# A change to a kernel

A Trainium2 kernel in raw Bass. Each change is traced through the code before it is run; then its result is given, and at the end why.

## The inputs

From the reference program:

~~~python
D_MODEL = 1024
BATCH = 1
SEQ = 256
DEPTH = 1
DEC_BATCH = 8
DEC_SEQ = 1
PAST_LEN = 1024
PAGE_SIZE = 128
R_HEADS = 4
R_DK = 128
R_DV = 256
R_CHUNK = 128
A_HEADS = 8
A_DH = 128
MOBA_BLOCK = 256
MOBA_TOPK = 3
Q_CHUNK = 64
ROPE_THETA = 10000.0
N_GROUPS = 4
EXPERTS_PER_GROUP = 8
N_EXPERTS = N_GROUPS * EXPERTS_PER_GROUP
D_EXPERT = 256
TOP_K_INNER = 2
EPS = 1e-6
R_QK_W = R_HEADS * R_DK
R_V_W = R_HEADS * R_DV
A_W = A_HEADS * A_DH
D_IN = 2 * R_QK_W + 2 * R_V_W + 3 * A_W + 2 * D_MODEL
kernel_name = 'retention_moba_hier_moe_step'
_drawn_inputs = setup_inputs
def setup_inputs(seed: int = 0) -> dict:
    key = jax.random.key(seed)
    ks = jax.random.split(key, 20)
    n_pages = PAST_LEN // PAGE_SIZE
    n_used = DEC_BATCH * n_pages
    n_pool = (n_used * 5 + 3) // 4
    perm = jax.random.permutation(ks[0], n_pool)
    page_table = perm[:n_used].reshape(DEC_BATCH, n_pages).astype(jnp.int32)
    f32 = jnp.float32
    nrm = lambda k, shape, s: jax.random.normal(k, shape, f32) * s
    return {
        'x_prompt': nrm(ks[1], (BATCH, SEQ, D_MODEL), 1.0),
        'x_sample': nrm(ks[2], (DEC_BATCH, DEC_SEQ, D_MODEL), 1.0),
        'cache_k': nrm(ks[3], (DEPTH, n_pool, PAGE_SIZE, A_HEADS, A_DH), 1.0),
        'cache_v': nrm(ks[4], (DEPTH, n_pool, PAGE_SIZE, A_HEADS, A_DH), 1.0),
        'state_ret': nrm(ks[5], (DEPTH, DEC_BATCH, R_HEADS, R_DK, R_DV), 0.1),
        'page_table': page_table,
        'norm_mix': 1.0 + nrm(ks[6], (DEPTH, D_MODEL), 0.02),
        'w_in': nrm(ks[7], (DEPTH, D_MODEL, D_IN), D_MODEL ** -0.5),
        'w_ret_o': nrm(ks[8], (DEPTH, R_V_W, D_MODEL), R_V_W ** -0.5),
        'w_att_o': nrm(ks[9], (DEPTH, A_W, D_MODEL), A_W ** -0.5),
        'w_o': nrm(ks[10], (DEPTH, D_MODEL, D_MODEL), D_MODEL ** -0.5),
        'norm_ffn': 1.0 + nrm(ks[11], (DEPTH, D_MODEL), 0.02),
        'w_router_group': nrm(ks[12], (DEPTH, D_MODEL, N_GROUPS), D_MODEL ** -0.5),
        'b_router_group': nrm(ks[13], (DEPTH, N_GROUPS), 0.01),
        'w_router_expert': nrm(ks[14], (DEPTH, D_MODEL, N_GROUPS, EXPERTS_PER_GROUP), D_MODEL ** -0.5),
        'b_router_expert': nrm(ks[15], (DEPTH, N_GROUPS, EXPERTS_PER_GROUP), 0.01),
        'w_gate': nrm(ks[16], (DEPTH, N_EXPERTS, D_MODEL, D_EXPERT), D_MODEL ** -0.5),
        'w_up': nrm(ks[17], (DEPTH, N_EXPERTS, D_MODEL, D_EXPERT), D_MODEL ** -0.5),
        'w_down': nrm(ks[18], (DEPTH, N_EXPERTS, D_EXPERT, D_MODEL), D_EXPERT ** -0.5),
        'norm_final': 1.0 + nrm(ks[19], (D_MODEL,), 0.02),
    }
def setup_inputs(seed=0):
    import zlib
    import numpy as np
    out = dict(_drawn_inputs(seed))
    spreads = {}
    factors = {'b_router_group': 8.0, 'b_router_expert': 5.99, 'norm_final': 2.826}
    for name, (base, spread) in spreads.items():
        noise = np.random.default_rng([zlib.crc32(name.encode()), seed]).standard_normal(out[name].shape)
        drawn = base * np.exp(spread * noise) if base else spread * noise
        out[name] = __import__('jax').numpy.asarray(drawn.astype(out[name].dtype))
    for name, factor in factors.items():
        out[name] = (out[name] * factor).astype(out[name].dtype)
    return out
~~~

## The kernel

This version passes the check below. Parts that the changes do not touch are left out, as marked.

~~~python
from contextlib import ExitStack
import numpy as np
import concourse.bass as bass
from concourse import mybir
from concourse.alu_op_type import AluOpType as ALU
ACT = mybir.ActivationFunctionType
AX = mybir.AxisListType
F32 = mybir.dt.float32
I32 = mybir.dt.int32
P = 128
DM = 1024
KT = DM // P
S = 256
NB = 8
T = S + NB
RH, RDV = 4, 256
AH, DH = 8, 128
PAST = 1024
NPG = PAST // P
NPOOL = 80
G, EPG = 4, 8
NE = G * EPG
DE = 256
FB = DE // P
CAP = 64
XT = (2 * T) // (CAP + 1)
NT = NE + XT
BIG = 1.0e30
EPS = 1e-6
TOPK = 3
ROWS = (P, P, NB)
_WIDTHS = [("ident", P), ("ones", P), ("upper", P), ("causal", 3 * P), ("rmask", RH * P), ("rdec", RH * P),
# ... lines 33 to 39 left out
CW = _at
def shape_constants():
    c = np.zeros((P, CW), np.float32)
    def put(name, value, rows=P):
        a, b = COL[name]
        c[:rows, a:b] = np.asarray(value, np.float32).reshape(-1, b - a)
# ... lines 46 to 54 left out
    put("rdec", np.tile(np.exp(ld[:, None] * (i + 1)).reshape(1, -1), (P, 1)))
# ... lines 56 to 64 left out
    put("edge", np.tile(CAP * np.arange(NT + 1), (P, 1)))
    put("slot", np.tile(np.arange(CAP), (P, 1)))
    put("first", np.tile(CAP * np.arange(NE), (P, 1)))
    put("gidx", np.tile(np.arange(G), (P, 1)))
    put("eidx", np.tile(np.arange(EPG), (P, 1)))
    put("tok", i[:, None] + P * np.arange(3)[None, :])
    put("tile", np.tile(np.arange(XT), (P, 1)))
    put("diag", np.tile(np.eye(NB).reshape(1, -1), (P, 1)))
    put("own", np.tile(np.eye(AH), (NB, 1)), NB * AH)
    n, m = np.meshgrid(np.arange(4), np.arange(4), indexing="ij")
    put("before", np.tile((m < n).reshape(1, -1), (P, 1)))
    put("after", np.tile((m > n).reshape(1, -1), (P, 1)))
    put("spread", np.repeat(np.eye(NB), AH, 1), NB)
    return c
LD = [float(np.log(1.0 - 2.0 ** (-5.0 - h))) for h in range(RH)]
ZR = 1024
RING = 6
UC = 256
N_IN = 8192 // UC
N_ATT, N_RET, N_GATE = 12, 12, 8
N_O = DM // UC
N_V = NB * NPG // 2
U_RETO = N_IN
U_V = U_RETO + N_O
U_ATTO = U_V + N_V
U_WO = U_ATTO + N_O
U_MOE = U_WO + N_O
KRING = 3
N_FIRST = 6
def in_column(n):
    if n < N_ATT:
        return 3072 + UC * n
    if n < N_ATT + N_RET:
        return UC * (n - N_ATT)
    return UC * n
def unit_signals(n):
    return 32 if U_V <= n < U_ATTO else 16
def slot_value(n):
    return sum(unit_signals(k) for k in range(n % RING, n + 1, RING))
def pages_until(n):
    return 0 if n < N_FIRST else (NB * NPG * (n - N_FIRST + 1)) // (N_IN - N_FIRST)
def build(nc, x_prompt, x_sample, cache_k, cache_v, state_ret, page_table, norm_mix, w_in, w_ret_o, w_att_o,
          w_o, norm_ffn, w_rg, b_rg, w_re, b_re, w_gate, w_up, w_down, norm_final, consts,
          y_prompt, y_sample, k_prompt, v_prompt, ret_prompt, k_sample, v_sample, ret_sample):
    ctx = ExitStack()
    with ctx:
        def sb(name, shape, dt=F32):
            return ctx.enter_context(nc.sbuf_tensor(name, shape, dt))
        def pb(name, shape):
            return ctx.enter_context(nc.psum_tensor(name, shape, F32))
        def sem(name):
            return ctx.enter_context(nc.semaphore(name))
        h2_rows = nc.dram_tensor("h2_rows", [T, DM], F32, kind="Internal").ap()
        y_rows = nc.dram_tensor("y_rows", [NT * CAP, DM], F32, kind="Internal").ap()
        ring = [sb(f"ring{i}", [P, 2048]) for i in range(RING)]
        kpage = [sb(f"kpage{i}", [P, DM]) for i in range(KRING)]
        cst = sb("cst", [P, CW])
        gain = sb("gain", [P, DM])
        xs = sb("xs", [P, 3, DM])
        hT = sb("hT", [P, KT, T])
        zatt = sb("zatt", [P, 2, 3072])
        zret = sb("zret", [P, 2, 3072])
        zdec = sb("zdec", [NB, 4096])
        attT = sb("attT", [P, AH, T])
        retT = sb("retT", [P, AH, T])
        zt = [sb(f"zt{i}", [P, T]) for i in range(2)]
        qb = [sb(f"qb{i}", [P, DM]) for i in range(2)]
        junkx = qb[1]
        scores = sb("scores", [P, NPG, NB * AH])
        vnT = sb("vnT", [P, NB * AH])
        sn8 = sb("sn8", [NB, AH])
# ... lines 136 to 140 left out
        st = sb("st", [P, 16])
# ... lines 142 to 149 left out
        wr = sb("wr", [P, KT, G + NE])
        brt = sb("brt", [P, G + NE])
        hnat = zret[:, :, :].rearrange("p a b -> p (a b)")[:, 0:3 * DM].rearrange("p (t d) -> p t d", t=3)
# ... lines 153 to 186 left out
        def small(rows, *dims):
            w = int(np.prod(dims))
            ap = rt[0:rows, r_at[0]:r_at[0] + w]
            r_at[0] += w
            if len(dims) == 2:
                ap = ap.rearrange("p (a b) -> p a b", a=dims[0])
            if len(dims) == 3:
                ap = ap.rearrange("p (a b c) -> p a b c", a=dims[0], b=dims[1])
            return ap
# ... lines 196 to 202 left out
        ge, rem, onA, onB = small(P, NT + 1), small(P, 1), small(P, 6, CAP), small(P, 6, NT)
        xcum, xt2, xexp, xall = small(1, NE), small(1, NE), small(1, XT + 1), small(1, 1)
        assert r_at[0] <= 3584
        zps = [pb(f"zps{i}", [P, 512]) for i in range(2)]
        nps = [pb(f"nps{i}", [P, 512]) for i in range(2)]
        bps = pb("bps", [P, 1024])
        mps = pb("mps", [P, 1024])
        def cc(name, rows=P):
            a, b = COL[name]
            return cst[0:rows, a:b]
        ident, ones, upper = cc("ident"), cc("ones"), cc("upper")
        (s_x, s_gain, s_const, s_tab, s_router_in) = map(sem, ("x_in", "gain_in", "const_in", "page_table_in", "router_in"))
        slot_in = [sem(f"slot_in{i}") for i in range(RING)]
        k_in = [sem(f"k_in{i}") for i in range(KRING)]
        v_used, e_G, page_done, dve, acts = map(sem, ("v_used", "e_G", "page_done", "dve_chain", "act_chain"))
        h_ready, hT_ps, hT_done = map(sem, ("h_ready", "hT_ps", "hT_done"))
        z_ready, zt_done, n_ready, n_done = map(sem, ("z_ready", "zt_done", "n_ready", "n_done"))
        z_free = [sem(f"z_free{i}") for i in range(2)]
        rope_done, pchain = map(sem, ("rope_done", "pool_chain"))
        qb_ps, qb_done = map(sem, ("qb_ps", "qb_done"))
        out_done = sem("out_done")
        a_T, a_Tc, a_S, a_P, a_PT, a_PTc, a_O, a_Oc, a_mx, a_ex, a_sc = map(sem, (
            "a_T", "a_Tc", "a_S", "a_P", "a_PT", "a_PTc", "a_O", "a_Oc", "a_mx", "a_ex", "a_sc"))
        r_T, r_Tc, r_B, r_Bc, r_Bs, r_qd, r_C, r_fin, r_N, r_X, r_Xc, r_sig, r_st = map(sem, (
            "r_T", "r_Tc", "r_B", "r_Bc", "r_Bs", "r_qd", "r_C", "r_fin", "r_N", "r_X", "r_Xc", "r_sig", "r_st"))
        d_T, d_Tc, d_V, d_S, d_O, d_mul, d_sig, d_N, d_X, d_Xc, d_qm = map(sem, (
            "d_T", "d_Tc", "d_V", "d_S", "d_O", "d_mul", "d_sig", "d_N", "d_X", "d_Xc", "d_qm"))
        st_in = [sem(f"st_in{i}") for i in range(2)]
        st_out = [sem(f"st_out{i}") for i in range(2)]
        kd_done = sem("kd_done")
        f_S, f_mx, f_ex, f_P, f_PT, f_PTc, f_att, f_new, f_nT, f_mm = map(sem, (
            "f_S", "f_mx", "f_ex", "f_P", "f_PT", "f_PTc", "f_att", "f_new", "f_nT", "f_mm"))
        m_done, h2_out, pw_zero, f_vo, f_own = map(sem, ("m_done", "h2_out", "pw_zero", "f_vo", "f_own"))
        h2_ready, h2T_ps, h2T_done, t_log, t_oh, t_pos, t_x, t_exp, t_tabs, t_idx, t_lhs, t_e2 = map(sem, (
            "h2_ready", "h2T_ps", "h2T_done", "t_log", "t_oh", "t_pos", "t_x", "t_exp", "t_tabs", "t_idx", "t_lhs", "t_e2"))
        x_in2 = [sem(f"xg_in{i}") for i in range(2)]
        e_T, e_Tc, e_GU, e_sg, e_ac, e_H, e_Hc, e_D, e_Dc = map(sem, (
            "e_T", "e_Tc", "e_GU", "e_sg", "e_ac", "e_H", "e_Hc", "e_D", "e_Dc"))
        y_out = [sem(f"y_out{i}") for i in range(2)]
        y_fill = sem("y_fill")
        o_w, pe_turn, pool_turn = map(sem, ("o_w", "pe_turn", "pool_turn"))
        o_x = sem("o_x")
        fg_in = [sem(f"fg_in{i}") for i in range(2)]
        fy = sem("fy")
        fgain = sem("fgain")
        block = ctx.enter_context(nc.Block())
        @block.sync
        def _(sp):
            sp.dma_start(ptab[:, :], page_table.rearrange("b n -> (b n)").rearrange("(o n) -> o n", o=1)).then_inc(s_tab, 16)
            def slot_free(n):
                old = n - RING
                if old < 0:
                    return
                if old < U_RETO:
                    sp.wait_ge(z_ready, 2 * (old + 1))
                elif old < U_V:
                    sp.wait_ge(z_ready, 2 * (old - U_RETO + 1) + 64)
                elif old < U_ATTO:
                    sp.wait_ge(v_used, old - U_V + 1)
                else:
                    sp.wait_ge(z_ready, 2 * (old - U_ATTO + 1) + 72)
            def unit(n, out, src):
                slot_free(n)
                sp.dma_start(out, src).then_inc(slot_in[n % RING], 16)
            def col_unit(n, w, c, inner):
                src = w.rearrange("(p k) c -> p k c", k=KT) if inner else w.rearrange("(k p) c -> p k c", p=P)
                unit(n, ring[n % RING][:, :].rearrange("p (k c) -> p k c", k=KT), src[:, :, c:c + UC])
            tab_waited = False
            pages = 0
            for n in range(N_IN):
                col_unit(n, w_in[0], in_column(n), True)
                if n >= 3 and not tab_waited:
                    sp.wait_ge(s_tab, 16)
                    tab_waited = True
                while pages < pages_until(n):
                    p = pages
                    if p >= KRING:
                        sp.wait_ge(page_done, p - KRING + 1)
                    pid = sp.value_load(ptab[0:1, p:p + 1], min_val=0, max_val=NPOOL - 1)
                    sp.dma_start(kpage[p % KRING][:, :],
# ... lines 283 to 297 left out
            def expert_unit(k, e):
                s = (U_MOE + k) % RING
                if k % 3 == 2:
                    sp.dma_start(ring[s][:, :].rearrange("p (f n) -> p f n", f=FB),
                                 w_down[0, bass.ds(e, 1)].rearrange("o (f p) n -> p (o f) n", p=P)).then_inc(slot_in[s], 16)
                else:
                    w = w_gate if k % 3 == 0 else w_up
                    sp.dma_start(ring[s][:, :],
                                 w[0, bass.ds(e, 1)].rearrange("o (p k) f -> p (o k f)", k=KT)).then_inc(slot_in[s], 16)
            for k in range(6):
                slot_free(U_MOE + k)
                expert_unit(k, k // 3)
            with sp.Fori(1, NE // 2) as i:
                for k in range(6):
                    sp.wait_ge((e_G, e_GU, e_D)[k % 3], i * 2 + (k // 3 - 1))
                    expert_unit(k, i * 2 + k // 3)
            sp.wait_ge(t_exp, 1)
            extra = sp.value_load(texp_i[0:1, XT:XT + 1], min_val=0, max_val=XT)
            with sp.Fori(0, XT // 2) as j:
                for a in range(2):
                    with sp.If(extra > j * 2 + a):
                        ex = sp.value_load(texp_i[0:1, bass.ds(j * 2 + a, 1)], min_val=0, max_val=NE - 1)
                        for k in range(3):
                            sp.wait_ge((e_G, e_GU, e_D)[k], j * 2 + (NE + a - 1))
                            expert_unit(3 * a + k, ex)
        @block.gpsimd
        def _(pool):
            link_n = [0]
            def link(ins):
                link_n[0] += 1
                ins.then_inc(pchain, 1)
                pool.wait_ge(pchain, link_n[0])
            def rope(z, zd, c, q, cd=0):
                for x, tmp, rows, t0, nt in ((z, rtmp, P, 0, 2), (zd, rtmd, NB, 2, 1)):
                    v = (x[:, 0:2, c:c + 256] if nt == 2 else x[0:NB, c + cd:c + cd + 256].unsqueeze(1))
                    a0, _ = COL["rope"]
                    tab = cst[0:rows, a0 + 256 * t0:a0 + 256 * (t0 + nt)].rearrange("p (t f d) -> p t f d", t=nt, f=4)
                    cos, sin = (tab[:, :, f + (2 if q else 0), :] for f in (0, 1))
                    for h in range(2):
                        x1, x2 = v[:, :, 128 * h:128 * h + 64], v[:, :, 128 * h + 64:128 * h + 128]
                        ta, tb = tmp[0:rows, 0:nt, h, 0:64], tmp[0:rows, 0:nt, h, 64:128]
                        pool.tensor_tensor(ta, x2, sin, ALU.mult)
                        link(pool.tensor_tensor(tb, x1, sin, ALU.mult))
                        pool.tensor_tensor(x1, x1, cos, ALU.mult)
                        link(pool.tensor_tensor(x2, x2, cos, ALU.mult))
                        pool.tensor_tensor(x1, x1, ta, ALU.subtract)
                        link(pool.tensor_tensor(x2, x2, tb, ALU.add))
            for k in range(XT * CAP // S):
                pool.dma_start(y_rows[NE * CAP + S * k:NE * CAP + S * (k + 1), :], x_prompt[0]).then_inc(y_fill, 16)
            pool.wait_ge(s_const, 16)
            for n in range(8):
                pool.wait_ge(n_done, 4 * (n + 1))
                rope(zatt, zdec, 256 * n, n < 4)
                pool.sem_inc(rope_done, 1)
            for t in range(2):
                pool.dma_start(k_prompt[0, 0].rearrange("s h d -> s (h d)")[P * t:P * (t + 1), :],
                               zatt[:, t, 1024:2048]).then_inc(out_done, 16)
            pool.dma_start(k_sample[0, :, 0].rearrange("b h d -> b (h d)"), zdec[0:NB, 1024:2048]).then_inc(out_done, 16)
            pool.wait_ge(n_done, 4 * N_ATT)
            for t in range(2):
                pool.dma_start(v_prompt[0, 0].rearrange("s h d -> s (h d)")[P * t:P * (t + 1), :],
                               zatt[:, t, 2048:3072]).then_inc(out_done, 16)
            pool.dma_start(v_sample[0, :, 0].rearrange("b h d -> b (h d)"), zdec[0:NB, 2048:3072]).then_inc(out_done, 16)
            for n in range(4):
                pool.wait_ge(n_done, 4 * (N_ATT + n + 1))
                rope(zret, zdec, 256 * n, n < 2, ZR)
                pool.sem_inc(rope_done, 1)
            a, b_ = COL["kdec"]
            for t in range(2):
                pool.tensor_tensor(kdd[:, t, :, :], zret[:, t, 512:1024].rearrange("p (h d) -> p h d", h=RH),
                                   cst[:, a:b_].unsqueeze(2).to_broadcast([P, RH, P]), ALU.mult).then_inc(kd_done, 1)
            pool.wait_ge(a_O, AH)
            for b in range(2):
                pool.dma_start(stt[b], state_ret[0, b].rearrange("h k v -> k h v")).then_inc(st_in[b], 16)
            for b in range(NB):
                pool.wait_ge(d_S, RH * (b + 1))
                pool.dma_start(ret_sample[0, b].rearrange("h k v -> k h v"), snw[b % 2]).then_inc(st_out[b % 2], 16)
                if b + 2 < NB:
                    pool.dma_start(stt[b % 2], state_ret[0, b + 2].rearrange("h k v -> k h v")).then_inc(st_in[b % 2], 16)
            pool.wait_ge(r_X, RH)
            pool.memset(pw, 0.0).then_inc(pw_zero, 1)
            for t, r in enumerate(ROWS):
                pool.wait_ge(h2_ready, t + 1)
                pool.dma_start(h2_rows[P * t:P * t + r, :], h2n[0:r, t, :]).then_inc(h2_out, 16)
            pool.wait_ge(h2_out, 48)
            pool.wait_ge(t_idx, 1)
            def gather(par):
                pool.indirect_dma_start(out=xg[par], out_offset=None, in_=h2_rows,
                                        in_offset=bass.IndirectOffsetOnAxis(ap=tcol[:, par:par + 1], axis=0),
                                        bounds_check=T - 1, oob_is_err=False).then_inc(x_in2[par], 16)
# ... lines 388 to 401 left out
            with pool.Fori(0, XT) as j:
                with pool.If(extra > j):
# ... lines 404 to 409 left out
                    pool.sem_inc(pool_turn, 1)
            pool.wait_ge(y_fill, 16 * (XT * CAP // S))
            pool.wait_ge(y_out[0], 16 * (NE // 2))
            pool.wait_ge(y_out[1], 16 * (NE // 2))
            for q in range(6):
                t, k = q // 2, q % 2
                r = ROWS[t]
                if q >= 2:
                    pool.wait_ge(fy, t)
                pool.indirect_dma_start(out=fbuf[k][0:r, :], out_offset=None, in_=y_rows,
                                        in_offset=bass.IndirectOffsetOnAxis(ap=taddr_i[0:r, 2 * t + k:2 * t + k + 1], axis=0),
                                        bounds_check=NT * CAP - 1, oob_is_err=False).then_inc(fg_in[k], 16)
            pool.wait_ge(out_done, 16 * 6)
            pool.wait_ge(st_out[0], 64)
            pool.wait_ge(st_out[1], 64)
        @block.scalar
        def _(act):
            act.dma_start(cst[:, :], consts).then_inc(s_const, 16)
            def load_x():
                for t in range(2):
                    act.dma_start(xs[:, t, :], x_prompt[0, P * t:P * (t + 1), :]).then_inc(s_x, 16)
                act.dma_start(xs[0:NB, 2, :], x_sample.rearrange("b s d -> (b s) d")).then_inc(s_x, 16)
            load_x()
            act.dma_start(gain[:, :], norm_mix.partition_broadcast(P).rearrange("p o d -> p (o d)")).then_inc(s_gain, 16)
            act.dma_start(wr[:, :, 0:G], w_rg[0].rearrange("(p k) g -> p k g", k=KT)).then_inc(s_router_in, 16)
            act.dma_start(wr[:, :, G:G + NE], w_re[0].rearrange("(p k) g e -> p k (g e)", k=KT)).then_inc(s_router_in, 16)
            act.dma_start(brt[:, 0:G], b_rg.partition_broadcast(P).rearrange("p o d -> p (o d)")).then_inc(s_router_in, 16)
            act.dma_start(brt[:, G:G + NE], b_re.partition_broadcast(P).rearrange("p o g e -> p (o g e)")).then_inc(s_router_in, 16)
            chain = [0]
            def link(ins):
                chain[0] += 1
                ins.then_inc(acts, 1)
                act.wait_ge(acts, chain[0])
            def copy(out, in_):
                return act.activation(out, in_, ACT.Copy)
            act.wait_ge(h_ready, 3)
            act.dma_start(gain[:, :], norm_ffn.partition_broadcast(P).rearrange("p o d -> p (o d)")).then_inc(s_gain, 16)
            for k in range(KT):
                act.wait_ge(hT_ps, k + 1)
                copy(hT[:, k, :], zps[k % 2][:, 0:T]).then_inc(hT_done, 1)
            def qbcast(b):
                act.wait_ge(qb_ps, b + 1)
                if b >= 2:
                    act.wait_ge(page_done, NPG * (b - 1))
                copy(qb[b % 2][:, :], bps[:, :]).then_inc(qb_done, 1)
            def rows_of(q):
                act.wait_ge(n_ready, q + 1)
                z, c = (zatt, P * q) if q < 24 else (zret, P * (q - 24))
                ps = nps[q % 2][:, 0:384].rearrange("p (t d) -> p t d", t=3)
                if q == 24:
                    act.wait_ge(f_nT, 1)
                    act.wait_ge(out_done, 96)
                copy(z[:, :, c:c + P], ps[:, 0:2, :]).then_inc(n_done, 1)
                c += 0 if q < 24 else ZR
                copy(zdec[0:NB, c:c + P], ps[0:NB, 2, :]).then_inc(n_done, 1)
            def block_rows(m):
                act.wait_ge(z_ready, m + 1)
                if m >= 2:
                    act.wait_ge(n_ready, m - 1)
                if 16 <= m < 24:
                    h = m - 16
                    copy(vnT[:, h:64:8], zps[m % 2][:, S:T]).then_inc(f_new, 1)
                copy(zt[m % 2][:, :], zps[m % 2][:, 0:T]).then_inc(zt_done, 1)
                if m >= 1:
                    rows_of(m - 1)
            for n in range(N_ATT + N_RET):
# ... lines 476 to 478 left out
                for fb in range(2):
                    block_rows(2 * n + fb)
                    if n >= N_ATT:
                        s = 2 * (n - N_ATT) + fb
                        if s % 3 == 0 and s > 0:
                            act.wait_ge(a_O, s // 3)
                            copy(attT[:, s // 3 - 1, 0:S], mps[:, 0:S]).then_inc(a_Oc, 1)
                        h, k = s // 3, s % 3
                        if k == 0:
                            act.wait_ge(a_T, h + 1)
                            copy(qkT[:, :], mps[:, 0:512]).then_inc(a_Tc, 1)
                        if k == 1:
                            act.wait_ge(a_mx, h + 1)
                            for t, (lo, hi) in enumerate(((0, 128), (128, 384))):
                                act.activation(sm[:, lo:hi], sm[:, lo:hi], ACT.Exp, bias=st[:, t:t + 1],
                                               accum_out=st[:, 2 + t:3 + t]).then_inc(a_ex, 1)
                        if k == 2:
                            act.wait_ge(a_PT, h + 1)
                            copy(pT[:, :], mps[:, 512:896]).then_inc(a_PTc, 1)
            rows_of(47)
            act.wait_ge(a_O, AH)
            copy(attT[:, AH - 1, 0:S], mps[:, 0:S]).then_inc(a_Oc, 1)
            act.wait_ge(n_done, 96)
            act.wait_ge(d_T, 1)
            copy(qkd[:, :, :].rearrange("p a b -> p (a b)"), mps[:, 0:64]).then_inc(d_Tc, 1)
            for n in range(N_GATE):
                for b in range(NB):
                    if pages_until(23 + n) <= NPG * b < pages_until(24 + n):
                        qbcast(b)
                for fb in range(2):
                    m = 48 + 2 * n + fb
                    act.wait_ge(z_ready, m + 1)
                    act.activation(sigT[:, 2 * n + fb, :], zps[m % 2][:, 0:T], ACT.Sigmoid).then_inc(z_free[m % 2], 1)
                    s = 2 * n + fb
                    r, k = s // 4, s % 4
                    if k == 0:
                        act.wait_ge(r_T, r + 1)
                        if r >= 1:
                            act.wait_ge(r_N, r)
                        copy(qkT[:, :], nps[0][:, :]).then_inc(r_Tc, 1)
                        act.activation(rsig[:, :, :], zret[:, :, 2048 + RDV * r:2048 + RDV * (r + 1)], ACT.Sigmoid).then_inc(r_sig, 1)
                    if k == 1:
                        act.wait_ge(r_B, r + 1)
                        act.wait_ge(r_Bc, r + 1)
                        copy(s1[:, :], nps[1][:, 256:512]).then_inc(r_Bs, 1)
                    if k == 3:
                        act.wait_ge(r_fin, r + 1)
                        act.dma_start(ret_prompt[0, 0, r], sfin[:, :]).then_inc(r_st, 16)
                        act.wait_ge(r_X, r + 1)
                        copy(retT[:, 2 * r:2 * r + 2, 0:S], nps[1][:, :].rearrange("p (a b) -> p a b", a=2)).then_inc(r_Xc, 1)
                b = n
                act.wait_ge(st_in[b % 2], 16 * (b // 2 + 1))
                for h in range(RH):
                    act.activation(stt[b % 2][:, h, :], stt[b % 2][:, h, :], ACT.Copy,
                                   scale=float(np.exp(LD[h]))).then_inc(d_mul, 1)
            act.wait_ge(qb_ps, NB)
            act.activation(rgd, zdec[0:NB, ZR + 2048:ZR + 3072], ACT.Sigmoid).then_inc(d_sig, 1)
            act.wait_ge(d_X, 1)
            copy(retT[:, :, S:T], nps[0][:, 0:64].rearrange("p (k b) -> p k b", k=8)).then_inc(d_Xc, 1)
            act.wait_ge(f_mx, 1)
            act.activation(sc64, sc64, ACT.Exp, bias=sm64[:, 2:3], accum_out=sm64[:, 3:4]).then_inc(f_ex, 1)
            act.activation(sm64[:, 4:5], sm64[:, 1:2], ACT.Exp, bias=sm64[:, 2:3]).then_inc(f_ex, 1)
            act.wait_ge(f_PT, 1)
            act.wait_ge(pw_zero, 1)
            for p in range(NPG):
                copy(pw_own[p], bps[:, 64 * p:64 * (p + 1)].rearrange("p (b h) -> p b h", b=NB)).then_inc(f_PTc, 1)
            act.wait_ge(y_fill, 16 * (XT * CAP // S))
            act.wait_ge(st_out[0], 16 * NB // 2)
            act.wait_ge(st_out[1], 16 * NB // 2)
# ... lines 548 to 550 left out
            for c in range(2):
                copy(sc64[:, 512 * c:512 * (c + 1)], nps[c][0:64, :]).then_inc(f_vo, 1)
            for k in range(8):
                m, q = 80 + k, 48 + k
                act.wait_ge(z_ready, m + 1)
                act.wait_ge(n_ready, q - 1)
                copy(zt[m % 2][:, :], zps[m % 2][:, 0:T]).then_inc(zt_done, 1)
            for k in range(KT):
                act.wait_ge(h2T_ps, k + 1)
                copy(h2T[:, k, :], zps[k % 2][:, 0:T]).then_inc(h2T_done, 1)
            act.wait_ge(t_lhs, 1)
            act.activation(tex1, tex1, ACT.Exp).then_inc(t_e2, 1)
            def x_copy(par, n):
                act.wait_ge(e_T, n)
                copy(xgT[par], zps[par][:, :]).then_inc(e_Tc, 1)
            def silu(par, n):
                act.wait_ge(e_GU, n)
                act.activation(hid[par], nps[par][0:CAP, 0:DE], ACT.Silu).then_inc(e_sg, 1)
            def h_copy(par, n, used):
                act.wait_ge(e_H, n)
                if used is not None:
                    act.wait_ge(e_D, used)
                copy(acT[par], zps[par][:, 0:FB * CAP]).then_inc(e_Hc, 1)
            def store(par, n, row):
                act.wait_ge(e_Dc, n)
                act.dma_start(y_rows[row, :], ysb[par]).then_inc(y_out[par], 16)
            x_copy(0, 1)
            silu(0, 1)
# ... lines 579 to 595 left out
            extra = act.value_load(texp_i[0:1, XT:XT + 1], min_val=0, max_val=XT)
            with act.Fori(0, XT) as j:
                with act.If(extra > j):
                    x_copy(0, j + (NE + 1))
                    silu(0, j + (NE + 1))
                    h_copy(0, j + (NE + 1), j + NE)
                    store(0, j + (NE + 1), bass.ds(j * CAP + NE * CAP, CAP))
            act.dma_start(gain[:, :], norm_final.rearrange("(o d) -> o d", o=1).partition_broadcast(P)
                          .rearrange("p o d -> p (o d)")).then_inc(fgain, 16)
            for t in range(3):
                act.wait_ge(o_x, t + 1)
                out = y_prompt[0, P * t:P * (t + 1), :] if t < 2 else y_sample.rearrange("b s d -> (b s) d")
                act.dma_start(out, xs[0:ROWS[t], t, :]).then_inc(o_w, 16)
            act.wait_ge(o_w, 48)
            act.wait_ge(r_st, 16 * RH)
        @block.tensor
        def _(pe):
            pe.wait_ge(s_const, 16)
            def tr(out, in_, rows):
                return pe.transpose(out, in_, ident[0:rows, 0:rows])
            def all_tiles(ps, src, k):
                for t, r in enumerate(ROWS):
                    mm = tr(ps[:, P * t:P * t + r], src[0:r, t, k:DM:KT], r)
                return mm
            pe.wait_ge(h_ready, 3)
            for k in range(KT):
                if k >= 2:
                    pe.wait_ge(hT_done, k - 1)
                all_tiles(zps[k % 2], hnat, k).then_inc(hT_ps, 1)
            pe.wait_ge(hT_done, KT)
            def features(n, fb, m, rhs):
                if fb == 0:
                    pe.wait_ge(slot_in[n % RING], slot_value(n))
                w = ring[n % RING][:, :].rearrange("p (k c) -> p k c", k=KT)
                for k in range(KT):
                    mm = pe.matmul(zps[m % 2][:, 0:T], w[:, k, P * fb:P * (fb + 1)], rhs[:, k, :],
                                   start=(k == 0), stop=(k == KT - 1))
                mm.then_inc(z_ready, 1)
            def rows_of(q, zi):
                pe.wait_ge(zt_done, q + 1)
                if q >= 2:
                    pe.wait_ge(n_done, 2 * (q - 1))
                for t, r in enumerate(ROWS):
                    mm = tr(nps[q % 2][0:r, P * t:P * (t + 1)], zt[zi][:, P * t:P * t + r], P)
                mm.then_inc(n_ready, 1)
            def qbcast(b):
                if b == 0:
                    pe.wait_ge(rope_done, 4)
                if b >= 1:
                    pe.wait_ge(qb_done, b)
                for c in range(2):
                    mm = pe.matmul(bps[:, 512 * c:512 * (c + 1)], ident[0:NB, b:b + 1].to_broadcast([NB, P]),
                                   qrow[:, 512 * c:512 * (c + 1)], start=True, stop=True)
                mm.then_inc(qb_ps, 1)
# ... lines 650 to 703 left out
            def d_out(b):
                if b == 0:
                    pe.wait_ge(d_Tc, 1)
                    pe.wait_ge(d_qm, 1)
                pe.wait_ge(d_S, RH * (b + 1))
                for h in range(RH):
                    mm = pe.matmul(mps[0:NB, RDV * h:RDV * (h + 1)], qmask[:, h, b, :], snw[b % 2][:, h, :],
                                   start=(b == 0 and h % 2 == 0), stop=(b == NB - 1),
                                   skip_group_check=True)
                mm.then_inc(d_O, 1)
# ... lines 714 to 781 left out
            pe.wait_ge(z_free[0], 8)
            pe.matmul(zps[0][0:64, 0:AH], cc("spread", NB), sn8[:, :], start=True, stop=True).then_inc(f_S, 1)
            pe.wait_ge(d_N, 1)
            pe.wait_ge(r_N, RH)
# ... lines 786 to 832 left out
                        pe.wait_ge(zt_done, 48 + k - 1)
                    features(U_WO + n, fb, m, mT)
                    if k >= 1:
                        rows_of(48 + k - 1, (m - 1) % 2)
            rows_of(55, 1)
            pe.wait_ge(h2_ready, 3)
            pe.wait_ge(zt_done, 56)
            for k in range(KT):
                if k >= 2:
                    pe.wait_ge(h2T_done, k - 1)
                all_tiles(zps[k % 2], h2n, k).then_inc(h2T_ps, 1)
            pe.wait_ge(h2T_done, KT)
            pe.wait_ge(s_router_in, 64)
            for t, r in enumerate(ROWS):
                for k in range(KT):
                    mm = pe.matmul(bps[0:r, 64 * t:64 * t + G + NE], h2T[:, k, P * t:P * t + r], wr[:, k, :],
                                   start=(k == 0), stop=(k == KT - 1))
            mm.then_inc(t_log, 1)
            pe.wait_ge(t_oh, 1)
            for t, r in enumerate(ROWS):
                for u in range(t + 1):
                    ru = ROWS[u]
                    lhs = ones[0:ru, 0:r] if u < t else upper[0:ru, 0:r]
                    pe.matmul(mps[0:r, NE * t:NE * (t + 1)], lhs, oh[0:ru, u, :], start=(u == 0), stop=(u == t))
            for t, r in enumerate(ROWS):
# ... lines 858 to 871 left out
            def x_tr(par, x_value, h_used):
                if h_used is not None:
                    pe.wait_ge(e_Hc, h_used)
                pe.wait_ge(x_in2[par], x_value)
                pe.sem_inc(pe_turn, 1)
                for k in range(KT):
                    mm = pe.transpose(zps[par][:, CAP * k:CAP * (k + 1)], xg[par][:, k:DM:KT], ident[0:CAP, 0:CAP])
                mm.then_inc(e_T, 1)
            def gate_up(par, half, n, more):
                pe.wait_ge(e_Tc, n)
                for a in range(2):
                    s = 3 * half + a
                    pe.wait_ge(slot_in[sl[s]], more + landed[s])
                    w = ring[sl[s]][:, :].rearrange("p (k f) -> p k f", k=KT)
                    for k in range(KT):
                        mm = pe.matmul(nps[par][0:CAP, DE * a:DE * (a + 1)], xgT[par][:, CAP * k:CAP * (k + 1)], w[:, k, :],
                                       start=(k == 0), stop=(k == KT - 1))
                    mm.then_inc((e_G, e_GU)[a], 1)
            def h_tr(par, n):
                pe.wait_ge(e_ac, n)
                pe.sem_inc(pe_turn, 1)
                for f in range(FB):
                    mm = pe.transpose(zps[par][:, CAP * f:CAP * (f + 1)], hid[par][:, P * f:P * (f + 1)], ident[0:CAP, 0:CAP])
                mm.then_inc(e_H, 1)
# ... lines 896 to 937 left out
        def _(v):
            chain = [0]
            def link(ins):
                chain[0] += 1
                ins.then_inc(dve, 1)
                v.wait_ge(dve, chain[0])
            def rsqrt(y, x, t):
                link(v.tensor_scalar(t.bitcast(I32), x.bitcast(I32), 1, None, ALU.logical_shift_right))
                link(v.tensor_scalar(y.bitcast(I32), t.bitcast(I32), -1.0, float(0x5F3759DF), ALU.mult, ALU.add))
                for _ in range(4):
                    link(v.scalar_tensor_tensor(out=t, in0=y, scalar=x, in1=y, op0=ALU.mult, op1=ALU.mult))
                    link(v.tensor_scalar(t, t, -0.5, 1.5, ALU.mult, ALU.add))
                    link(v.tensor_tensor(y, y, t, ALU.mult))
            def norm_rows(src, gain, out, t, ready):
                r = ROWS[t]
                link(v.tensor_tensor_reduce(junkx[0:r, :], src[0:r, t, :], src[0:r, t, :], 1.0, 0.0, ALU.mult, ALU.add,
                                            st[0:r, 8:9]))
                link(v.tensor_scalar(st[0:r, 9:10], st[0:r, 8:9], 1.0 / DM, EPS, ALU.mult, ALU.add))
                rsqrt(st[0:r, 10:11], st[0:r, 9:10], st[0:r, 11:12])
                link(v.scalar_tensor_tensor(out=out[0:r, t, :], in0=src[0:r, t, :], scalar=st[0:r, 10:11],
                                            in1=gain[0:r, :], op0=ALU.mult, op1=ALU.mult))
                if ready is not None:
                    v.sem_inc(ready, 1)
            v.wait_ge(s_x, 48)
            v.wait_ge(s_gain, 16)
            v.wait_ge(s_const, 16)
            for t in range(3):
                norm_rows(xs, gain, hnat, t, h_ready)
            pages = 0
            def page(p):
                b, pg = p // NPG, p % NPG
                v.wait_ge(k_in[p % KRING], 16 * (p // KRING + 1))
                if pg == 0:
                    v.wait_ge(qb_done, b + 1)
                for h in range(AH):
                    kh = kpage[p % KRING][:, P * h:P * (h + 1)]
                    ins = v.tensor_tensor_reduce(kh, kh, qb[b % 2][:, P * h:P * (h + 1)], 1.0, 0.0, ALU.mult, ALU.add,
                                                 scores[:, pg, AH * b + h:AH * b + h + 1])
                ins.then_inc(page_done, 1)
            def a_soft(h):
# ... lines 978 to 1005 left out
            def r_soft(r, k):
                if k == 1:
                    v.wait_ge(r_Tc, r + 1)
                    a, _ = COL["rdec"]
                    if r >= 1:
                        v.wait_ge(r_C, r)
                    v.tensor_tensor(qdT[:, :], qkT[:, 128:256], cst[:, a + P * r:a + P * (r + 1)], ALU.mult).then_inc(r_qd, 1)
                    v.wait_ge(r_B, r + 1)
                    a, _ = COL["rmask"]
# ... lines 1015 to 1031 left out
            def group_norm(o, sig, gate, rows):
                link(v.bn_stats(gst[0:rows, 0:6], o))
                link(v.bn_aggr(gst[0:rows, 6:8], gst[0:rows, 0:6]))
                link(v.tensor_scalar(gst[0:rows, 9:10], gst[0:rows, 7:8], EPS, None, ALU.add))
                rsqrt(gst[0:rows, 8:9], gst[0:rows, 9:10], gst[0:rows, 10:11])
                v.tensor_scalar(gy[0:rows, :], o, gst[0:rows, 6:7], gst[0:rows, 8:9], ALU.subtract, ALU.mult)
                link(v.tensor_tensor(gate, gate, sig, ALU.mult))
                link(v.tensor_tensor(gate, gate, gy[0:rows, :], ALU.mult))
# ... lines 1040 to 1081 left out
            v.tensor_tensor(w1, w1, cc("before", 64), ALU.mult)
            link(v.tensor_tensor(w2, w2, cc("after", 64), ALU.mult))
# ... lines 1084 to 1100 left out
            for k in range(8):
                m = 64 + k
                v.wait_ge(z_ready, m + 1)
                v.tensor_tensor(mT[:, k, :], zps[m % 2][:, 0:T], sigT[:, k, :], ALU.mult).then_inc(z_free[m % 2], 1)
            v.wait_ge(f_PT, 1)
            v.wait_ge(f_new, 8)
# ... lines 1107 to 1111 left out
            for k in range(8):
                m = 72 + k
                v.wait_ge(z_ready, m + 1)
                v.tensor_tensor(mtmp[k % 2], zps[m % 2][:, 0:T], sigT[:, 8 + k, :], ALU.mult).then_inc(z_free[m % 2], 1)
                v.wait_ge(z_free[m % 2], (m - 48) // 2 + 1)
                v.tensor_tensor(mT[:, k, :], mT[:, k, :], mtmp[k % 2], ALU.add).then_inc(m_done, 1)
            v.wait_ge(s_x, 96)
            for k in range(8):
                q = 48 + k
                v.wait_ge(n_ready, q + 1)
                ps = nps[q % 2][:, 0:384].rearrange("p (t d) -> p t d", t=3)
                v.tensor_tensor(xs[:, 0:2, P * k:P * (k + 1)], xs[:, 0:2, P * k:P * (k + 1)], ps[:, 0:2, :],
                                ALU.add).then_inc(n_done, 1)
                v.tensor_tensor(xs[0:NB, 2, P * k:P * (k + 1)], xs[0:NB, 2, P * k:P * (k + 1)], ps[0:NB, 2, :],
                                ALU.add).then_inc(n_done, 1)
            v.wait_ge(n_done, 112)
            v.wait_ge(s_gain, 32)
            for t in range(3):
                norm_rows(xs, gain, h2n, t, h2_ready)
            link(v.memset(lg, 0.0))
            v.wait_ge(t_log, 1)
            for t, r in enumerate(ROWS):
                ins = v.tensor_tensor(lg[0:r, t, :], bps[0:r, 64 * t:64 * t + G + NE], brt[0:r, :], ALU.add)
                link(ins)
            gl = lg[:, :, 0:G]
            def first_max(vals, w, idx, mx, hot, tmp):
                wide = [P, 3, w]
                ix = idx.unsqueeze(1).to_broadcast(wide)
                link(v.tensor_reduce(mx, vals, AX.X, ALU.max))
                link(v.tensor_tensor(tmp, vals, mx.unsqueeze(2).to_broadcast(wide), ALU.is_lt))
                link(v.tensor_scalar(tmp, tmp, 64.0, None, ALU.mult))
                link(v.tensor_tensor(tmp, tmp, ix, ALU.add))
                link(v.tensor_reduce(imin, tmp, AX.X, ALU.min))
                link(v.tensor_tensor(hot, imin.unsqueeze(2).to_broadcast(wide), ix, ALU.is_equal))
# ... lines 1146 to 1213 left out
            def hidden(par, n):
                v.wait_ge(e_sg, n)
                v.tensor_tensor(hid[par], hid[par], nps[par][0:CAP, DE:2 * DE], ALU.mult).then_inc(e_ac, 1)
            def y_copy(par, n, out_value):
                v.wait_ge(e_D, n)
                if out_value is not None:
                    v.wait_ge(y_out[par], out_value)
                v.tensor_copy(ysb[par], (bps, mps)[par][0:CAP, :]).then_inc(e_Dc, 1)
# ... lines 1222 to 1248 left out
_IN = ["x_prompt", "x_sample", "cache_k", "cache_v", "state_ret", "page_table", "norm_mix", "w_in", "w_ret_o", "w_att_o",
       "w_o", "norm_ffn", "w_router_group", "b_router_group", "w_router_expert", "b_router_expert", "w_gate", "w_up",
       "w_down", "norm_final"]
_OUT = [(1, S, DM), (NB, 1, DM), (1, 1, S, AH, DH), (1, 1, S, AH, DH), (1, 1, RH, P, RDV), (1, NB, 1, AH, DH),
        (1, NB, 1, AH, DH), (1, NB, RH, P, RDV)]
def kernel(**inputs):
# ... lines 1255 to 1258 left out
    for name in _IN:
        a = np.ascontiguousarray(inputs[name])
        arrays["in_" + name] = a
        args.append(nc.dram_tensor("in_" + name, a.shape, mybir.dt.from_np(a.dtype), kind="ExternalInput").ap())
    arrays["shape_constants"] = shape_constants()
    args.append(nc.dram_tensor("shape_constants", [P, CW], F32, kind="ExternalInput").ap())
    for i, shape in enumerate(_OUT):
        args.append(nc.dram_tensor(f"out_{i}", list(shape), F32, kind="ExternalOutput").ap())
# ... lines 1267 to 1270 left out
~~~

## The check

Each version is built for the chip and then run in the instruction-level simulator with its race detector on. The run must end, and the outputs must be finite and agree with the reference within bounds. A version can fail by a data race, a semaphore race, a deadlock, NaN or inf, wrong values, a read of memory that it has not written, or a refusal by the build. The simulator fills memory that was never written with NaN and refuses most reads of bytes that still belong to an earlier tile.

## Change 1, to the kernel above

~~~diff
--- before.py
+++ after.py
@@ -120,6 +120,7 @@
         kpage = [sb(f"kpage{i}", [P, DM]) for i in range(KRING)]
         cst = sb("cst", [P, CW])
         gain = sb("gain", [P, DM])
+        gT = sb("gT", [P, KT])
         xs = sb("xs", [P, 3, DM])
         hT = sb("hT", [P, KT, T])
         zatt = sb("zatt", [P, 2, 3072])
@@ -212,6 +213,7 @@
             return cst[0:rows, a:b]
         ident, ones, upper = cc("ident"), cc("ones"), cc("upper")
         (s_x, s_gain, s_const, s_tab, s_router_in) = map(sem, ("x_in", "gain_in", "const_in", "page_table_in", "router_in"))
+        s_ident, s_gT, s_wre, h_sq, h_rs = map(sem, ("ident_in", "gain_column_in", "router_expert_in", "h_square", "h_rsqrt"))
         slot_in = [sem(f"slot_in{i}") for i in range(RING)]
         k_in = [sem(f"k_in{i}") for i in range(KRING)]
         v_used, e_G, page_done, dve, acts = map(sem, ("v_used", "e_G", "page_done", "dve_chain", "act_chain"))
@@ -248,6 +250,9 @@
         block = ctx.enter_context(nc.Block())
         @block.sync
         def _(sp):
+            for t in range(2):
+                sp.dma_start(xs[:, t, :], x_prompt[0, P * t:P * (t + 1), :]).then_inc(s_x, 16)
+            sp.dma_start(xs[0:NB, 2, :], x_sample.rearrange("b s d -> (b s) d")).then_inc(s_x, 16)
             sp.dma_start(ptab[:, :], page_table.rearrange("b n -> (b n)").rearrange("(o n) -> o n", o=1)).then_inc(s_tab, 16)
             def slot_free(n):
                 old = n - RING
@@ -342,8 +347,7 @@
                         link(pool.tensor_tensor(x2, x2, cos, ALU.mult))
                         pool.tensor_tensor(x1, x1, ta, ALU.subtract)
                         link(pool.tensor_tensor(x2, x2, tb, ALU.add))
-            for k in range(XT * CAP // S):
-                pool.dma_start(y_rows[NE * CAP + S * k:NE * CAP + S * (k + 1), :], x_prompt[0]).then_inc(y_fill, 16)
+            pool.dma_start(wr[:, :, G:G + NE], w_re[0].rearrange("(p k) g e -> p k (g e)", k=KT)).then_inc(s_wre, 16)
             pool.wait_ge(s_const, 16)
             for n in range(8):
                 pool.wait_ge(n_done, 4 * (n + 1))
@@ -366,6 +370,8 @@
             for t in range(2):
                 pool.tensor_tensor(kdd[:, t, :, :], zret[:, t, 512:1024].rearrange("p (h d) -> p h d", h=RH),
                                    cst[:, a:b_].unsqueeze(2).to_broadcast([P, RH, P]), ALU.mult).then_inc(kd_done, 1)
+            for k in range(XT * CAP // S):
+                pool.dma_start(y_rows[NE * CAP + S * k:NE * CAP + S * (k + 1), :], x_prompt[0]).then_inc(y_fill, 16)
             pool.wait_ge(a_O, AH)
             for b in range(2):
                 pool.dma_start(stt[b], state_ret[0, b].rearrange("h k v -> k h v")).then_inc(st_in[b], 16)
@@ -424,17 +430,13 @@
             pool.wait_ge(st_out[1], 64)
         @block.scalar
         def _(act):
-            act.dma_start(cst[:, :], consts).then_inc(s_const, 16)
+            act.dma_start(gT[:, :], norm_mix.rearrange("o (p k) -> p (o k)", k=KT)).then_inc(s_gT, 16)
+            act.dma_start(cst[:, 0:2 * P], consts[:, 0:2 * P]).then_inc(s_ident, 16)
+            act.dma_start(cst[:, 2 * P:CW], consts[:, 2 * P:CW]).then_inc(s_const, 16)
             def load_x():
                 for t in range(2):
                     act.dma_start(xs[:, t, :], x_prompt[0, P * t:P * (t + 1), :]).then_inc(s_x, 16)
                 act.dma_start(xs[0:NB, 2, :], x_sample.rearrange("b s d -> (b s) d")).then_inc(s_x, 16)
-            load_x()
-            act.dma_start(gain[:, :], norm_mix.partition_broadcast(P).rearrange("p o d -> p (o d)")).then_inc(s_gain, 16)
-            act.dma_start(wr[:, :, 0:G], w_rg[0].rearrange("(p k) g -> p k g", k=KT)).then_inc(s_router_in, 16)
-            act.dma_start(wr[:, :, G:G + NE], w_re[0].rearrange("(p k) g e -> p k (g e)", k=KT)).then_inc(s_router_in, 16)
-            act.dma_start(brt[:, 0:G], b_rg.partition_broadcast(P).rearrange("p o d -> p (o d)")).then_inc(s_router_in, 16)
-            act.dma_start(brt[:, G:G + NE], b_re.partition_broadcast(P).rearrange("p o g e -> p (o g e)")).then_inc(s_router_in, 16)
             chain = [0]
             def link(ins):
                 chain[0] += 1
@@ -442,11 +444,18 @@
                 act.wait_ge(acts, chain[0])
             def copy(out, in_):
                 return act.activation(out, in_, ACT.Copy)
-            act.wait_ge(h_ready, 3)
-            act.dma_start(gain[:, :], norm_ffn.partition_broadcast(P).rearrange("p o d -> p (o d)")).then_inc(s_gain, 16)
+            act.wait_ge(s_x, 48)
+            act.activation(qb[0][:, :], xs[:, 1, :], ACT.Square, accum_out=st[:, 13:14]).then_inc(h_sq, 1)
+            act.wait_ge(h_rs, 1)
+            act.activation(hnat[:, 1, :], xs[:, 1, :], ACT.Copy, scale=st[:, 10:11]).then_inc(h_ready, 1)
+            act.wait_ge(s_gT, 16)
             for k in range(KT):
                 act.wait_ge(hT_ps, k + 1)
-                copy(hT[:, k, :], zps[k % 2][:, 0:T]).then_inc(hT_done, 1)
+                act.activation(hT[:, k, :], zps[k % 2][:, 0:T], ACT.Copy, scale=gT[:, k:k + 1]).then_inc(hT_done, 1)
+            act.dma_start(gain[:, :], norm_ffn.partition_broadcast(P).rearrange("p o d -> p (o d)")).then_inc(s_gain, 16)
+            act.dma_start(wr[:, :, 0:G], w_rg[0].rearrange("(p k) g -> p k g", k=KT)).then_inc(s_router_in, 16)
+            act.dma_start(brt[:, 0:G], b_rg.partition_broadcast(P).rearrange("p o d -> p (o d)")).then_inc(s_router_in, 16)
+            act.dma_start(brt[:, G:G + NE], b_re.partition_broadcast(P).rearrange("p o g e -> p (o g e)")).then_inc(s_router_in, 16)
             def qbcast(b):
                 act.wait_ge(qb_ps, b + 1)
                 if b >= 2:
@@ -610,7 +619,7 @@
             act.wait_ge(r_st, 16 * RH)
         @block.tensor
         def _(pe):
-            pe.wait_ge(s_const, 16)
+            pe.wait_ge(s_ident, 16)
             def tr(out, in_, rows):
                 return pe.transpose(out, in_, ident[0:rows, 0:rows])
             def all_tiles(ps, src, k):
@@ -623,6 +632,7 @@
                     pe.wait_ge(hT_done, k - 1)
                 all_tiles(zps[k % 2], hnat, k).then_inc(hT_ps, 1)
             pe.wait_ge(hT_done, KT)
+            pe.wait_ge(s_const, 16)
             def features(n, fb, m, rhs):
                 if fb == 0:
                     pe.wait_ge(slot_in[n % RING], slot_value(n))
@@ -842,7 +852,8 @@
                     pe.wait_ge(h2T_done, k - 1)
                 all_tiles(zps[k % 2], h2n, k).then_inc(h2T_ps, 1)
             pe.wait_ge(h2T_done, KT)
-            pe.wait_ge(s_router_in, 64)
+            pe.wait_ge(s_router_in, 48)
+            pe.wait_ge(s_wre, 16)
             for t, r in enumerate(ROWS):
                 for k in range(KT):
                     mm = pe.matmul(bps[0:r, 64 * t:64 * t + G + NE], h2T[:, k, P * t:P * t + r], wr[:, k, :],
@@ -958,11 +969,25 @@
                                             in1=gain[0:r, :], op0=ALU.mult, op1=ALU.mult))
                 if ready is not None:
                     v.sem_inc(ready, 1)
+            link(v.memset(st[:, 14:15], 1.0))
             v.wait_ge(s_x, 48)
-            v.wait_ge(s_gain, 16)
+            link(v.tensor_tensor_reduce(junkx[:, :], xs[:, 0, :], xs[:, 0, :], 1.0, 0.0, ALU.mult, ALU.add, st[:, 12:13]))
+            link(v.tensor_tensor_reduce(junkx[0:NB, :], xs[0:NB, 2, :], xs[0:NB, 2, :], 1.0, 0.0, ALU.mult, ALU.add,
+                                        st[0:NB, 14:15]))
+            v.wait_ge(h_sq, 1)
+            hx, hy, ht = st[:, 12:15], st[:, 9:12], st[:, 6:9]
+            link(v.tensor_scalar(hx, hx, 1.0 / DM, EPS, ALU.mult, ALU.add))
+            link(v.tensor_scalar(ht.bitcast(I32), hx.bitcast(I32), 1, None, ALU.logical_shift_right))
+            link(v.tensor_scalar(hy.bitcast(I32), ht.bitcast(I32), -1.0, float(0x5F3759DF), ALU.mult, ALU.add))
+            for _ in range(3):
+                link(v.tensor_tensor(ht, hy, hy, ALU.mult))
+                link(v.tensor_tensor(ht, ht, hx, ALU.mult))
+                link(v.tensor_scalar(ht, ht, -0.5, 1.5, ALU.mult, ALU.add))
+                link(v.tensor_tensor(hy, hy, ht, ALU.mult))
+            v.sem_inc(h_rs, 1)
+            v.tensor_scalar(hnat[:, 0, :], xs[:, 0, :], st[:, 9:10], None, ALU.mult).then_inc(h_ready, 1)
+            v.tensor_scalar(hnat[0:NB, 2, :], xs[0:NB, 2, :], st[0:NB, 11:12], None, ALU.mult).then_inc(h_ready, 1)
             v.wait_ge(s_const, 16)
-            for t in range(3):
-                norm_rows(xs, gain, hnat, t, h_ready)
             pages = 0
             def page(p):
                 b, pg = p // NPG, p % NPG
@@ -1125,7 +1150,7 @@
                 v.tensor_tensor(xs[0:NB, 2, P * k:P * (k + 1)], xs[0:NB, 2, P * k:P * (k + 1)], ps[0:NB, 2, :],
                                 ALU.add).then_inc(n_done, 1)
             v.wait_ge(n_done, 112)
-            v.wait_ge(s_gain, 32)
+            v.wait_ge(s_gain, 16)
             for t in range(3):
                 norm_rows(xs, gain, h2n, t, h2_ready)
             link(v.memset(lg, 0.0))
~~~

### Trace

1. The hunks in order.
   - New SBUF tensor `gT` [P, 8]. New semaphores `s_ident, s_gT, s_wre, h_sq, h_rs`.
   - Sync: three loads of `xs` on `s_x`, ahead of `ptab`.
   - Pool: the two `y_fill` DMAs leave the head. A load of `wr[:, :, G:G+NE]` on `s_wre` takes their place, and they reappear after the `kdd` multiplies.
   - Scalar: `gT` is loaded. `cst` is split at column 256 between `s_ident` and `s_const`. The first `load_x()` call and the norm_mix `gain` load go. Router and `gain` loads move behind the hT loop. Added are a Square of `xs[:, 1]` into `qb[0]` and `st` column 13, a scaled copy into `hnat[:, 1]`, and hT copies scaled by `gT`.
   - PE: `s_ident` first, `s_const` after hT. `s_router_in` is waited to 48, plus `s_wre`.
   - Vector: a joint rsqrt on three columns replaces three `norm_rows` calls. `s_gain` is waited to 16.

2. `xs` and `s_x`. Three DMAs with `.then_inc(s_x, 16)` give 48, and `v.wait_ge(s_x, 48)` and `act.wait_ge(s_x, 48)` need all three. The later `v.wait_ge(s_x, 96)` needs a second round. `load_x` is still defined, and its second call lies in left-out lines. Can that round satisfy the 48 waits early? It is issued from Scalar, which by then has passed its own 48 and `h_rs`, and `h_rs` is raised by Vector after its own 48. So neither 48 can be met by mixed rounds. At 96 all six are required, so the change of queue does not matter.

3. `gT`. `norm_mix.rearrange("o (p k) -> p (o k)", k=KT)` puts gain[8p+k] at `gT[p, k]`. `all_tiles` transposes `src[0:r, t, k:DM:KT]`, so output partition p holds feature k+8p. For k=0, p=1 it is feature 8; for k=7, p=127 it is 1023. These match `gT[:, k:k + 1]`. Multiplying by the gain after the transpose is the same product, since the transpose only moves values. `act.wait_ge(s_gT, 16)` precedes the first read. The size-1 `o` grouped with k follows a form like `p (o k f)` used in the expert units. The new tensor costs 32 bytes a partition; the full space total cannot be formed here.

4. Operands on Scalar. `scale=st[:, 10:11]` and `scale=gT[:, k:k + 1]` are fp32 [128,1]. The Trainium skill's ScalarE page gives scale and bias as immediates or per-partition pointers, and the activation-table page allows SBUF or PSUM operands and the accumulator output. Reading `zps` in PSUM and writing `hT` in SBUF is legal. Square with `accum_out` gives a sum over 1024 elements per partition.

5. Are all elements of `hx = st[:, 12:15]` written before use? Column 12 comes from the linked reduce over 128 rows. Column 13 comes from Scalar, 128 rows, behind `v.wait_ge(h_sq, 1)`. Column 14 is memset to 1.0 for 128 rows under `link`, then rows 0:8 are overwritten under `link`. Nothing is left unwritten. Rows 8 to 127 of column 14 become 1/1024 + EPS, positive and finite, and only `st[0:NB, 11:12]` is read from that result. `hy` is 9:12 and `ht` is 6:9; the ranges do not overlap.

6. The iteration. ht = hy², then times x, then 1.5 − 0.5·ht, then hy·ht: Newton's step. The relative error starts near 3.4e-2, then about 1.7e-3, 4e-6, and fp32 rounding after the third. The fp32 handling of the integer seed costs at most some tens of units in the last place of hy, which the steps absorb. Three trips instead of four are enough. The column map is 9→tile 0, 10→tile 1, 11→tile 2, as used.

7. Ordering across Vector and Scalar. Every step that feeds another is linked. `v.sem_inc(h_rs, 1)` stands after a link that has waited for completion of the last `hy` write, so Scalar reads a finished column 10. Does a cycle exist? Scalar raises `h_sq` before waiting `h_rs`; Vector waits `h_sq` after reduces that need only `s_x`. No cycle.

8. `h_ready` has two Vector increments and one Scalar increment, each attached to its own `hnat` write. `pe.wait_ge(h_ready, 3)` can be met only by all three. Scalar's own wait at 3 is removed: it guarded the overwrite of `gain` by norm_ffn. No early `norm_rows` call reads `gain` now, so that hazard has gone. The wait also stood before the hT copies, which have `hT_ps`.

9. Scratch buffers. Scalar's Square fills `qb[0]`, while Vector's `junkx` is `qb[1]`; they are disjoint. Scalar next writes `qb[0]` in `qbcast(0)`, after `h_rs`, which implies that the Square completed. Its write of `qb[1]` follows `hT_ps`, behind Vector's linked reduces. `hnat` aliases `zret`; `zret` writes come from `rows_of` after PE has consumed `hnat` and signalled. Aliases of `xs` that others may write are in left-out lines, but Pool and later Vector steps stand behind PE results, and these need `h_ready` 3. By then all `xs` reads have finished: the two Vector normalising instructions and the Scalar copy carry the increments.

10. `cst` split. `ident` and `ones` are the first two widths of P, so columns 0:256 cover both. The hT transposes use only `ident`, largest slice 128×128. `upper` and `spread` come after `pe.wait_ge(s_const, 16)`. Do Pool or Vector read columns 0:256 relying on `s_const` alone? Pool's printed reads are `rope` and `kdec`. Vector's printed reads are `rdec`, `rmask`, `before` and `after`. `a_soft` and `r_soft` are partly left out, yet they run after PE products that themselves follow `s_ident`. `page` reads no constants.

11. `gain`. The only early DMA is now norm_ffn, so `s_gain` ends at 16 and `v.wait_ge(s_gain, 16)` is exact before the h2 norms. A stale wait for 32 would hang; the printed one is changed.

12. Router. `s_router_in` now gets `wr[:, :, 0:G]` and two `brt` loads: 48. The expert columns come from Pool with `s_wre` 16. Both are waited by PE before the matmuls. Vector's `brt` read follows `t_log`, hence follows both.

13. `y_fill`. XT = 528 // 65 = 8, so 8·64 // 256 = 2 DMAs, final value 32, covering rows 2048 to 2559. They are issued before `pool.wait_ge(a_O, AH)` and need only `n_done` progress. Could Scalar's wait on `y_fill` close a cycle? It is far later, after it has itself given all `n_done` that Pool needs. Extra-tile stores to those rows follow that wait on Scalar's queue, so the fills have landed. The final Pool gather also waits on them.

14. Semaphores. About 122 exist; five more make about 127, of the 256 on the core, of which some are reserved. Vector's move of `s_const` behind the norm removes nothing that the new block reads, since `st`, `xs` and `hnat` are its only operands besides immediates and `junkx`.

15. Weighing. No printed line leads to a failure. The riskiest new access is Scalar's scale read of `st[:, 10:11]` written by Vector; the linked last Newton step followed by `v.sem_inc(h_rs, 1)` closes it. Remaining risk lies in unseen uses of the `st` columns, an unseen wait, and the space total. The forecast is that the version passes.

Verdict before the run: it passes the check (chance of passing: 86 in 100).

### Result

The version passed the check. It also gave the right result on a Trainium2 chip.

## Why change 1 passed

A near version failed with a data race:

~~~text
RaceCondition: Single-core race (core 0)
WRITE(qb1) without proper synchronization with prior op WRITE(qb1) which is DVE instruction #2, but this WRITE is only synchronized with DVE instructions through #1.
Prior Instruction I-5641 : DVE TENSOR_TENSOR_REDUCE wait:S[x_in]>=48 out=[dt.float32@qb1_set:[[1024, 128], [1, 1024]], dt.float32@st_set+12:[[16, 128], [1, 1]]] in=[dt.float32@xs_set:[[3072, 128], [1, 1024]], dt.float32@xs_set:[[3072, 128], [1, 1024]], 0, 1] isa_opcode=174 verify=True op_name=TENSOR_TENSOR_REDUCE rd1_en=True subdim=0 shape=CustomDveShape.TTSS imm2=0.0 row=1 perf_max=0 stateful=False 
[cut]
~~~

From that version to this one:

~~~diff
--- before.py
+++ after.py
@@ -214,5 +214,5 @@
         ident, ones, upper = cc("ident"), cc("ones"), cc("upper")
         (s_x, s_gain, s_const, s_tab, s_router_in) = map(sem, ("x_in", "gain_in", "const_in", "page_table_in", "router_in"))
-        s_ident, s_gT, h_sq, h_rs = map(sem, ("ident_in", "gain_column_in", "h_square", "h_rsqrt"))
+        s_ident, s_gT, s_wre, h_sq, h_rs = map(sem, ("ident_in", "gain_column_in", "router_expert_in", "h_square", "h_rsqrt"))
         slot_in = [sem(f"slot_in{i}") for i in range(RING)]
         k_in = [sem(f"k_in{i}") for i in range(KRING)]
@@ -348,5 +348,5 @@
                         pool.tensor_tensor(x1, x1, ta, ALU.subtract)
                         link(pool.tensor_tensor(x2, x2, tb, ALU.add))
-            pool.dma_start(wr[:, :, G:G + NE], w_re[0].rearrange("(p k) g e -> p k (g e)", k=KT)).then_inc(s_router_in, 16)
+            pool.dma_start(wr[:, :, G:G + NE], w_re[0].rearrange("(p k) g e -> p k (g e)", k=KT)).then_inc(s_wre, 16)
             pool.wait_ge(s_const, 16)
             for n in range(8):
@@ -853,5 +853,6 @@
                 all_tiles(zps[k % 2], h2n, k).then_inc(h2T_ps, 1)
             pe.wait_ge(h2T_done, KT)
-            pe.wait_ge(s_router_in, 64)
+            pe.wait_ge(s_router_in, 48)
+            pe.wait_ge(s_wre, 16)
             for t, r in enumerate(ROWS):
                 for k in range(KT):
@@ -971,5 +972,5 @@
             link(v.memset(st[:, 14:15], 1.0))
             v.wait_ge(s_x, 48)
-            v.tensor_tensor_reduce(junkx[:, :], xs[:, 0, :], xs[:, 0, :], 1.0, 0.0, ALU.mult, ALU.add, st[:, 12:13])
+            link(v.tensor_tensor_reduce(junkx[:, :], xs[:, 0, :], xs[:, 0, :], 1.0, 0.0, ALU.mult, ALU.add, st[:, 12:13]))
             link(v.tensor_tensor_reduce(junkx[0:NB, :], xs[0:NB, 2, :], xs[0:NB, 2, :], 1.0, 0.0, ALU.mult, ALU.add,
                                         st[0:NB, 14:15]))
~~~

Both Vector square-sums write their elementwise products to one scratch: `junkx` is `qb[1]`. The first covers `junkx[:, :]`, the second `junkx[0:NB, :]`, so rows 0 to 7 are written twice by consecutive instructions. In this version the first stands in `link(...)`, which adds 1 to `dve` and makes Vector wait for it before the second is issued.

The near version leaves that reduce bare. Its message reports WRITE(qb1) after WRITE(qb1). The prior write is DVE instruction #2, with output `st_set+12`, which is the bare reduce. The later write is synchronized only through #1, the linked memset of `st[:, 14:15]`. The later instruction's own line is cut, but the next reduce into `junkx` is the one that fits: it is issued straight after the bare reduce, when Vector has waited on `dve` only for the memset. Nobody reads those products, yet the checker still wants the two writes ordered by a semaphore, queue order not being enough. That rule comes from the message. The Trainium skill's VectorE page states the need for a semaphore only for a same-engine read after write, and does not decide two writes.

The same `link` also covers column 12, which the bare reduce wrote and the later `hx` step reads. In the original kernel `norm_rows` linked every use of `junkx`. The diff also moves the load of the expert router columns from `s_router_in` to its own `s_wre`; those lines do not touch `qb1`, and the printed part of the message says nothing about them. Whether the near version would go wrong on a chip is not run.

The trace in hindsight. The forecast was right. Step 9 comes nearest to the deciding point: it names `junkx` as `qb[1]` and speaks of "Vector's linked reduces", but only to separate them from Scalar's writes. The overlap of the two reduces in rows 0 to 7 is never asked about. Step 7 covers steps that feed another, which a discarded product does not, and step 15 picks the scale read of `st[:, 10:11]` as riskiest. Steps 9 and 10 rested partly on left-out lines for aliases of `xs` and for `a_soft` and `r_soft`. The pass settles, for the simulator, the doubts on unseen `st` columns, unseen waits and space; the chip run gave the right result.

To carry over. When reductions with a throwaway elementwise output are unrolled by hand, check that two consecutive ones on Vector whose writes to a shared scratch overlap have a wait or an explicit drain between them, even though nothing reads that output.
